# Hybrid layer: mLSTM heads, decay-gated attention, cross-attention, seven-product feed-forward

A Trainium2 kernel in Tile, and a series of changes to it. Each change is traced through the code, then its result is given.

The kernel splits fp32 operands into a high and a low F32R part and forms most products from three matmuls (`mm3`). The mLSTM heads run first. The eight attention heads then run as a software pipeline of `slot` calls: each slot transposes and applies older values, takes a row maximum, exponentiates, and issues one new score part, while `filler` spends a budget of matmul steps on the projections listed in `units`. Buffers come from tags with fixed slot counts, such as seven `act`, five `w4`, two `wr` and three `wh`, and three `sc` banks in PSUM. The framework derives semaphores from tile accesses and frees a slot after its last accessor. `in_order` adds dependencies so that the work of a slot on each compute engine keeps the order of the code.

## The inputs

The reference program's inputs, by name, type and shape:

~~~text
x: float32 [1, 1024, 1024]
mem: float32 [1, 256, 1024]
ln1: float32 [1, 1024]
w_in: float32 [1, 1024, 3600]
ml_conv_w: float32 [1, 4, 1024]
ml_conv_b: float32 [1, 1024]
ml_b_i: float32 [1, 4]
ml_b_f: float32 [1, 4]
ml_norm: float32 [1, 512]
fx_b_f: float32 [1, 8]
w_out: float32 [1, 1024, 1024]
ln_x: float32 [1, 1024]
ln_mem: float32 [1, 1024]
w_xq: float32 [1, 1024, 1024]
w_xkv: float32 [1, 1024, 2048]
w_xo: float32 [1, 1024, 1024]
ln2: float32 [1, 1024]
w_ff1: float32 [1, 1024, 4096]
w_ff2: float32 [1, 4096, 1024]
ln_f: float32 [1024]
~~~

## The kernel

This version passes the check below. Parts that the changes do not touch are left out, as marked.

~~~python
from contextlib import ExitStack, contextmanager
import numpy as np
import concourse.bass as bass
import concourse.tile as tile
from concourse import mybir
from concourse._compat import with_exitstack
F32 = mybir.dt.float32
F32R = mybir.dt.float32r
AF = mybir.ActivationFunctionType
ALU = mybir.AluOpType
PSUM = bass.MemoryType.PSUM
DRAM = bass.MemoryType.DRAM
COMPUTE = (mybir.EngineType.PE, mybir.EngineType.Activation, mybir.EngineType.DVE, mybir.EngineType.Pool)
P = 128
T = 1024
TH = 512
D = 1024
KT = D // P
NM = 256
MLH = 4
FXH = 8
FXD = 64
XH = 4
DFF = 4096
KX = 1
CA, CB = {0: (2, 2), 1: (1, 2), 2: (1, 4)}[KX]
EPS = 1e-6
BIG = 1e30
# ... lines 29 to 35 left out
def hybrid_layer(ctx: ExitStack, tc: tile.TileContext, a: dict, out: bass.AP):
    nc = tc.nc
    v, s, g = nc.vector, nc.scalar, nc.gpsimd
    pool = ctx.enter_context(tc.tile_pool(name="sb", bufs=1))
    psum = ctx.enter_context(tc.tile_pool(name="ps", bufs=1, space=PSUM))
    dram = ctx.enter_context(tc.tile_pool(name="dr", bufs=1, space=DRAM))
    count = [0]
    def name(tag):
        count[0] += 1
        return f"{tag}_{count[0]}"
    def sb(tag, shape, bufs, dt=F32):
        return pool.tile(shape, dt, tag=tag, name=name(tag), bufs=bufs)
    def act(dt=F32R):
        return sb("act", [P, 8, TH], 7, dt)
    def quarters(dt=F32):
        t = act(dt).rearrange("p (i a) b -> p i (a b)", i=4)
        return [t[:, i] for i in range(4)]
    BUFS = dict(a=1, b=2, c=2, d=2, e=2, f=2, p=2, y=1)
    def w4(shape=(P, 1024), dt=F32):
        t = sb("w4", [P, 1024], 5, dt)[: shape[0]]
        return t.rearrange("p (a b) -> p a b", b=shape[2]) if len(shape) == 3 else t
    def z4():
        return sb("z4", [P, T + 3], 2)
    def w2(tag, n=512, dt=F32, p=P):
        return sb("r_" + tag, [P, 512], BUFS[tag], dt)[:p, :n]
    def col(tag, n=1, bufs=3):
        return sb("c_" + tag, [P, 8], bufs)[:, :n]
    PBUFS = dict(sc=3, mm=1, m2=1, tp=2, ov=1)
    def ps_tile(tag):
        return psum.tile([P, 512], F32, tag=tag, name=name(tag), bufs=PBUFS[tag])
    def sc():
        return ps_tile("sc")
    def tp():
        return ps_tile("tp")
    def ov_():
        return ps_tile("ov")
    turn = [0]
    banks = ["mm", "tp", "m2", "tp"]
    def mm():
        tag = banks[turn[0] % len(banks)]
        turn[0] += 1
        return ps_tile(tag)
    def const(n, shape, dt=F32):
        return pool.tile(shape, dt, tag=n, name=n, bufs=1)
# ... lines 80 to 93 left out
    vec = const("vec", [P, a["vec"].shape[1]])
    def split(hi, lo, src, scale=None):
        if scale is None:
            s.activation(hi, src, AF.Copy)
            return v.tensor_tensor(out=lo, in0=src, in1=hi.bitcast(F32), op=ALU.subtract)
        else:
            s.activation(hi, src, AF.Copy, scale=scale)
            return v.scalar_tensor_tensor(out=lo, in0=src, scalar=scale, in1=hi.bitcast(F32), op0=ALU.mult, op1=ALU.subtract)
# ... lines 102 to 104 left out
    def in_order():
# ... lines 106 to 109 left out
        for i in traced[start:]:
            if i.engine not in COMPUTE:
                continue
            if i.engine in last_of:
                tc.add_manual_dep(
# ... lines 115 to 120 left out
    def rotate(*tags):
        spare[tags] = spare.get(tags, -1) + 1
        return w2(tags[spare[tags] % len(tags)])
    def weights(src, n=1024):
        return weight_parts(weight_load(src, n))
    last_raw = []
    def weight_load(src, n=1024):
        raw = sb("wr", [P, 1024], 2)[:, :n]
        last_raw[:] = [load(raw, src)]
        return raw
    def weight_parts(raw):
        n = raw.shape[1]
        hi = sb("wh", [P, 1024], 3, F32R)[:, :n]
        lo = sb("wl", [P, 1024], 3, F32R)[:, :n]
        split(hi, lo, raw)
        return hi, lo
    def mm3(ps, w, x, first, last, more=False):
        nc.tensor.matmul(ps, w[1], x[0], start=first, stop=False, skip_group_check=more)
        nc.tensor.matmul(ps, w[0], x[1], start=False, stop=False, skip_group_check=more)
        nc.tensor.matmul(ps, w[0], x[0], start=False, stop=last, skip_group_check=more)
    def both(pair, f):
        return f(pair[0]), f(pair[1])
    def rsqrt_guess(out_, sums, scale, n, over=None):
        var = col("var", n)
        if over is None:
# ... lines 146 to 151 left out
    def rsqrt_begin(out_, var, n):
        y = col("y", n)
        g.tensor_tensor(out=y, in0=var, in1=half[:, :n], op=ALU.pow)
        return lambda: refine(out_, var, y, n)
    def refine(out_, var, y, n):
        t = col("t", n)
        v.tensor_tensor(out=t, in0=y, in1=y, op=ALU.mult)
        v.scalar_tensor_tensor(out=t, in0=t, scalar=-0.5, in1=var, op0=ALU.mult, op1=ALU.mult)
        v.scalar_tensor_tensor(out=out_, in0=t, scalar=1.5, in1=y, op0=ALU.add, op1=ALU.mult)
    def rsqrt_cols(*args):
        rsqrt_guess(*args)()
    def spread(ps, cols, n):
        for t in range(n):
            nc.tensor.matmul(ps[:, t * P : (t + 1) * P], cols[:, t : t + 1].broadcast_to([P, P]), ident, start=True, stop=True)
    def sum_cols(ps, src, n):
        for t in range(n):
            nc.tensor.matmul(ps[:, t : t + 1], src[:, t * P : (t + 1) * P], ones, start=True, stop=True)
    def square_sum(acc, x, first, by=s, add=v):
# ... lines 170 to 174 left out
        if not first:
            add.tensor_tensor(out=acc, in0=sq, in1=acc, op=ALU.add)
    def rsqrt_sums(acc, r, nt, parts=1, bank=None, over=None, how=rsqrt_cols):
        ps = (bank or ov_)()
        for t in range(nt):
# ... lines 180 to 183 left out
    rowd = dram.tile([4, T], F32, name="rowd")
    def to_row(dst, cols, n, at, bank=None):
        ps = (bank or ov_)()
        nc.tensor.transpose(ps[:n, :P], cols, ident)
        s.activation(dst[:n, :P], ps[:n, :P], AF.Copy)
        load(at.rearrange("o (t q) -> (o t) q", t=n), dst[:n, :P])
        w = min(dst.shape[1], n * P)
        return load(dst, at[:, :w].broadcast_to([P, w]))
    row = const("row", [P, T])
    rcol = const("rcol", [P, 8])
    def proj(w, x, tiles, kn=KT, order=None, into=None):
        wv = both(w, lambda t: t.rearrange("p (k c) -> p k c", k=kn))
        for half, n in order or [(hf, n) for n in range(tiles) for hf in range(2)]:
# ... lines 197 to 200 left out
    VEC = {}
# ... lines 202 to 205 left out
    kxd = dram.tile([XH, P, 2, 2, NM], F32, name="kxd")
    vxd = dram.tile([XH, P, 2, 2, NM], F32, name="vxd")
    hmd = dram.tile([P, 2, KT, NM], F32, name="hmd")
# ... lines 209 to 234 left out
    def mv_of(hd, t):
        return mv[hd // 2][:, t, hd % 2 * 256 : hd % 2 * 256 + 256]
    def mv_sink(t, c, ps):
        o = mv[c][:, t].rearrange("p (h e c) -> p h e c", h=2, e=2)
        split(o[:, :, 0], o[:, :, 1], ps.rearrange("p (h c) -> p h c", h=2), rcol[:, t : t + 1])
    def load_x(hf, i):
        for k in range(4 * i, 4 * i + 4):
            load(xs[hf][k], a["x"][:, k, hf * TH : hf * TH + TH])
    def load_x(hf, k):
        load(xs[hf][k], a["x"][:, k, hf * TH : hf * TH + TH])
# ... lines 245 to 256 left out
    GC = 16
    WV = 256 + GC
# ... lines 259 to 261 left out
    def cut_x(hf, k, n=1):
        for c in range(0, TH, TH // n):
            c = slice(c, c + TH // n)
            split(h[hf][0][:, k, c], h[hf][1][:, k, c], xs[hf][k][:, c], vec[:, VEC["ln1"] + k :][:, 0:1])
    def first_values(hf, k, ts):
        w = both(ws[k // 3], lambda z: z[:, k % 3])
        for t in ts:
            mm3(tiles[hf][t], both(h[hf], lambda z: z[:, k, t * P : (t + 1) * P]), w, k == 0, k == KT - 1)
    def cut_w(k):
        w = both(ws[k // 3], lambda z: z[:, k % 3, :256])
        split(*w, raws[k // 4][:, k % 4 * 256 : k % 4 * 256 + 256])
    def cut_gates(i):
        w = both(ws[i], lambda z: z[:, :, 256:])
        split(*w, wg_raw[:, 3 * i : min(3 * i + 3, KT)])
    wide = [w4() for _ in range(3)]
    pairs_ = lambda hf, k: (xa, xb)[hf][:, k - 1 : k + 1].rearrange("p a b -> p (a b)")
    def square_to(t, hf, k):
        s.activation(t, pairs_(hf, k), AF.Square)
    def add_to(t, u):
        return v.tensor_tensor(out=t, in0=t, in1=u, op=ALU.add)
    small = w4()
    GW = 12
    z, e, q, lf = (small[:, i:j].rearrange("p (t c) -> p t c", c=c) for i, j, c in ((0, 128, GC), (128, 224, GW), (224, 320, GW), (320, 416, GW)))
    def first_sink(hf, t):
        ps = tiles[hf][t]
        mv_sink(4 * hf + t, 0, ps[:, :256])
        v.tensor_scalar(out=z[:, 4 * hf + t], in0=ps[:, 256:], scalar1=rcol[:, 4 * hf + t : 4 * hf + t + 1], scalar2=None, op0=ALU.mult)
# ... lines 289 to 330 left out
    def row_first():
        to_row(row, rcol, 8, rowd[0:1])
# ... lines 333 to 348 left out
    rows = dram.tile([MLH, T], F32, name="rows")
    left = dram.tile([MLH, TH], F32, name="left")
    gcol = const("gcol", [P, 8, MLH])
    emc = const("emc", [P, 8, MLH])
    decay = dram.tile([2, 2, GW, T], F32, name="decay")
# ... lines 354 to 377 left out
    def gate_cols():
# ... lines 379 to 384 left out
        for sign in range(2):
            split(cut[0], cut[1], cum, 1.0 - 2.0 * sign)
            for p_ in range(2):
                load(decay[sign, p_], cut[p_].bitcast(F32))
    def token_major(w_src, sink, cs=(0, 1), between={}):
        for c in cs:
            ws = [both(weights(w_src[c, i]), lambda t: t.rearrange("p (k c) -> p k c", k=4)) for i in range(2)]
            for t in range(8):
                if t in between:
                    between[t]()
                hf, tt = divmod(t, 4)
                ps = mm()[:, 0:256]
                for k in range(KT):
                    x = both(h[hf], lambda z: z[:, k, tt * P : (tt + 1) * P])
                    mm3(ps, x, both(ws[k // 4], lambda z: z[:, k % 4]), k == 0, k == KT - 1)
                sink(t, c, ps)
    def conv_silu(n, hi, lo):
        w = weights(a["w_in"][n])
        z = z4()
# ... lines 404 to 413 left out
        v.scalar_tensor_tensor(out=y, in0=t, scalar=1.0, in1=y, op0=ALU.add, op1=ALU.mult)
        split(hi, lo, y, 0.5)
        return y
    def carried(hd, y):
        cols = col("m", 8, 1)
        m0, m1, n_ = (cols[:, i : i + 1] for i in range(3))
        load(m0, rows[hd : hd + 1, TH - 1 : TH].broadcast_to([P, 1]))
        kw = w2("b")
        load(kw, left[hd : hd + 1].broadcast_to([P, TH]))
        v.scalar_tensor_tensor(out=kw, in0=y[:, :TH], scalar=0.5 * float(P) ** -0.5, in1=kw, op0=ALU.mult, op1=ALU.mult, accum_out=n_)
        kt = mm() if hd else ov_()
        for j in range(4):
            nc.tensor.transpose(kt[:, j * P : (j + 1) * P], kw[:, j * P : (j + 1) * P], ident)
        kh, kl = w2("d", dt=F32R), w2("e", dt=F32R)
        split(kh, kl, kt)
        ps = mm()
        for j in range(4):
            for t in (kl, kh):
                nc.tensor.matmul(ps[:, 0:256], t[:, j * P : (j + 1) * P], mv_of(hd, j), start=j == 0 and t is kl, stop=j == 3 and t is kh)
        c32 = w2("c", P)
        s.activation(c32, ps[:, P : 2 * P], AF.Copy)
        v.tensor_tensor(out=c32, in0=ps[:, 0:P], in1=c32, op=ALU.add)
        c2 = w2("p", 2 * P, F32R)
        hi, lo = c2[:, 0:P], c2[:, P:]
        v.tensor_scalar(out=n_, in0=n_, scalar1=0.5, scalar2=None, op0=ALU.mult)
        v.tensor_scalar(out=m1, in0=m0, scalar1=-1.0, scalar2=None, op0=ALU.mult)
        split(hi, lo, c32)
        return m1, (hi, lo), n_
    def carry(hd, q, y, m1, c, n_):
        e = w2("c")
        load(e, rows[hd : hd + 1, TH:].broadcast_to([P, TH]))
        s.activation(e, e, AF.Exp, bias=m1)
        ps = mm()
        mm3(ps, c, both(q, lambda t: t[:, TH:]), True, True)
        num, den = w2("f"), w2("b")
        v.tensor_tensor(out=num, in0=ps, in1=e, op=ALU.mult)
        v.scalar_tensor_tensor(out=den, in0=y[:, TH:], scalar=n_, in1=e, op0=ALU.mult, op1=ALU.mult)
        return num, den
    mix = dram.tile([2, 2, P, KT, TH], F32, name="mix")
    facd = dram.tile([MLH, T], F32, name="facd")
    def ml_head(hd, q, k, og, num1, den1):
# ... lines 455 to 458 left out
        for hf in range(2):
            nmb = w2("a")
            load(nmb, rows[hd : hd + 1, hf * TH : hf * TH + TH].broadcast_to([P, TH]))
            num = ov_()
            acc = den1 if hf else w2("b")
            last = 4 * hf + 3
            for j in range(4 * hf, last + 1):
                d0 = j - 4 * hf
                c0 = min(d0 * P, 256)
                sp = sc()
                ks = both(k, lambda z: z[:, j * P : (j + 1) * P])
                mm3(sp[:, c0:], ks, both(q, lambda z: z[:, hf * TH + c0 : hf * TH + TH]), True, True)
                wt = acc if j == 0 else w2("c")
                s.activation(wt[:, c0:], nmb[:, c0:], AF.Exp, bias=gcol[:, j, hd : hd + 1])
# ... lines 473 to 479 left out
                vj = mv_of(hd, j)
                mm3(num[:, c0:], (vj[:, :P], vj[:, P:]), (wh[:, c0:], wl[:, c0:]), d0 == 0, j == last)
            sq = w2("c")
            if hf:
                nsb = num1
                v.tensor_tensor(out=nsb, in0=num, in1=nsb, op=ALU.add)
                s.activation(sq, nsb, AF.Square)
            else:
                nsb = w2("f")
                s.activation(nsb, num, AF.Copy)
                s.activation(sq, num, AF.Square)
            ps = sc()
            sum_cols(ps[:, 0:4], acc, 4)
            sum_cols(ps[:, 4:8], sq, 4)
            s.activation(dens[:, 4 * hf : 4 * hf + 4], ps[:, 0:4], AF.Abs)
            v.tensor_copy(sqs[:, 4 * hf : 4 * hf + 4], ps[:, 4:8])
            nums.append(nsb)
        v.tensor_tensor(out=dens, in0=dens, in1=emc[:, :, hd], op=ALU.max)
        rd = col("rd", 8)
        v.reciprocal(rd, dens)
        v.tensor_tensor(out=sqs, in0=sqs, in1=rd, op=ALU.mult)
        v.tensor_tensor(out=sqs, in0=sqs, in1=rd, op=ALU.mult)
        rsqrt_cols(fac, sqs, 1.0 / P, 8)
        v.tensor_tensor(out=fac, in0=fac, in1=rd, op=ALU.mult)
        yield
        for hf in range(2):
            fb = w2("a")
            at = facd[hd : hd + 1]
            if hf == 0:
                to_row(fb, fac, 8, at, sc)
            else:
                load(fb, at[:, TH:].broadcast_to([P, TH]))
            yield
            y = nums[hf]
            v.scalar_tensor_tensor(out=y, in0=y, scalar=vec[:, VEC["ml_norm"] + hd : VEC["ml_norm"] + hd + 1], in1=fb, op0=ALU.mult, op1=ALU.mult)
            v.scalar_tensor_tensor(out=y, in0=og[:, hf * TH : hf * TH + TH], scalar=1.0, in1=y, op0=ALU.add, op1=ALU.mult)
            yh, yl = w2("y", dt=F32R), y.bitcast(F32R)
            split(yh, yl, y, 0.5)
            load(mix[hf, 0, :, hd], yh.bitcast(F32))
            load(mix[hf, 1, :, hd], yl.bitcast(F32))
    fqk = dram.tile([2, 2, 4, P, T], F32, name="fqk")
    def fx_project(which, n):
        w = weights(a["w_in"][12 + 4 * which + n])
        for _, hf, ps in proj(w, h, 1):
            lo = w2("p")
            v.scalar_tensor_tensor(out=lo, in0=ps, scalar=1.0 if which else FXD ** -0.5, in1=row[:, hf * TH : hf * TH + TH], op0=ALU.mult, op1=ALU.mult)
            hi = w2("p", dt=F32R)
            split(hi, lo.bitcast(F32R), lo)
            load(fqk[which, 0, n, :, hf * TH : hf * TH + TH], hi.bitcast(F32))
            load(fqk[which, 1, n, :, hf * TH : hf * TH + TH], lo)
    fvd = dram.tile([FXH, P, 8, 2 * FXD], F32, name="fvd")
    def fv_sink(t, c, ps):
        o = rotate("b", "p", "c").bitcast(F32R).rearrange("p (h e c) -> p h e c", h=4, e=2)
        split(o[:, :, 0], o[:, :, 1], ps.rearrange("p (h c) -> p h c", h=4), rcol[:, t : t + 1])
        load(fvd[4 * c : 4 * c + 4, :, t].rearrange("h p c -> p h c"), o.bitcast(F32).rearrange("p h e c -> p h (e c)"))
    closing = iter(())
    def ml_project(hd):
        qk = quarters(F32R) if hd % 2 else [w4(dt=F32R) for _ in range(4)]
        q, k = qk[:2], qk[2:]
        yk = conv_silu(MLH + hd, *k)
        next(closing, None)
        fx_project(0, hd)
        next(closing, None)
        state = carried(hd, yk)
        next(closing, None)
        yq = conv_silu(hd, *q)
        fx_project(1, hd)
# ... lines 547 to 552 left out
        return q, k, og, *sums
    banks[:] = ["tp", "m2", "tp", "sc", "mm", "sc", "sc"]
    turn[0] = 0
    token_major(a["w_mv"], mv_sink, (1,), {2: row_first, 4: gate_rows})
    gate_cols()
    banks[:] = ["mm", "tp", "m2", "tp"]
    closing = mem_prepare()
    ready = ml_project(0)
    for hd in range(MLH):
        closing = ml_head(hd, *ready)
        next(closing)
        if hd < MLH - 1:
            ready = ml_project(hd + 1)
    stacks = []
    for _ in range(2):
        t = act().rearrange("p a b -> p (a b)").rearrange("p (i c) -> p i c", i=4)
        g.memset(t[0:FXD, 2:4].bitcast(F32), 0.0)
        g.memset(t[32:34, 2].bitcast(F32), 1.0)
# ... lines 571 to 573 left out
    def fx_load(hd):
        n, e = divmod(hd, 2)
        hs = stacks[hd % 2]
        rng = slice(e * FXD, e * FXD + FXD)
        lo_, up = slice(0, FXD), slice(FXD, P)
        for rows_, i, which, part in ((lo_, 0, 0, 0), (up, 0, 0, 1), (lo_, 1, 1, 0), (up, 1, 1, 0), (up, 2, 0, 0), (up, 3, 1, 1)):
            coming.append((hs[rows_, i], fqk[which, part, n, rng, :]))
        for at_, i, sign in ((0, 2, 0), (32, 3, 1)):
            coming.append((hs[at_ : at_ + 2, i], decay[sign, :, MLH + hd, :]))
    def fx_step():
        if coming:
            dst, src = coming.pop(0)
            load(dst.bitcast(F32), src)
    masks = []
    def mask():
        while masks:
            nc.tensor.matmul(masks.pop(0), identb, causal, start=False, stop=True)
    class Tile:
        def __init__(self, hd, i, pt):
            self.hd, self.i, self.pt = hd, i, pt
            self.wid = (i + 1) * P
            step = 384 if self.wid == 640 else TH
            self.parts = [(c0, min(c0 + step, self.wid)) for c0 in range(0, self.wid, step)]
            self.mxs, self.dens = col("mx", 2), col("den", 2)
            self.ps = []
        def score(self, e):
            qs, kh, qs2, kl = (stacks[self.hd % 2][:, i] for i in range(4))
            it = slice(self.i * P, self.wid)
            c0, c1 = self.parts[e]
            c2 = max(c1, c0 + 256)
            sp = sc()
            nc.tensor.matmul(sp[:, : c2 - c0], qs2[:, it], kl[:, c0:c2], start=True, stop=False)
            nc.tensor.matmul(sp[:, : c2 - c0], qs[:, it], kh[:, c0:c2], start=False, stop=c1 < self.wid)
            if c1 == self.wid:
                masks.append(sp[:, c1 - c0 - P : c1 - c0])
            self.ps.append(sp[:, : c1 - c0])
        def top(self, e):
            v.tensor_reduce(out=self.mxs[:, e : e + 1], in_=self.ps[e], axis=mybir.AxisListType.X, op=ALU.max, negate=True)
            if e:
                v.tensor_tensor(out=self.mxs[:, 1:2], in0=self.mxs[:, 0:1], in1=self.mxs[:, 1:2], op=ALU.min)
        def exp(self, e):
            s.activation(self.pt[:, slice(*self.parts[e])], self.ps[e], AF.Exp, bias=self.mxs[:, e : e + 1], accum_out=self.dens[:, e : e + 1])
            if e:
                s.activation(self.mxs[:, 0:1], self.mxs[:, 0:1], AF.Exp, bias=self.mxs[:, 1:2], scale=-1.0)
        def scale(self):
            den = self.dens[:, 0:1]
            if len(self.parts) > 1:
                v.scalar_tensor_tensor(out=den, in0=den, scalar=self.mxs[:, 0:1], in1=self.dens[:, 1:2], op0=ALU.mult, op1=ALU.add)
            v.reciprocal(den, den)
            for e, c in enumerate(self.parts):
                x = self.pt[:, slice(*c)]
                g.tensor_scalar(out=x, in0=x, scalar1=den, scalar2=self.mxs[:, 0:1] if e + 1 < len(self.parts) else 1.0, op0=ALU.mult, op1=ALU.mult)
    cut_turn = [0]
    class Values:
        def __init__(self, hd, hf, j, pts, fv, ov):
            self.hd, self.hf, self.j, self.pts, self.fv, self.ov = hd, hf, j, pts, fv, ov
            self.d0 = max(0, j - 4 * hf)
            self.last = j == 4 * hf + 3
        def turn(self):
            self.ps = tp()
            for d in range(self.d0, 4):
                nc.tensor.transpose(self.ps[:, d * P : (d + 1) * P], self.pts[d][:, self.j * P : (self.j + 1) * P], ident)
                mask()
# ... lines 637 to 649 left out
        def add(self):
            c0 = min(self.d0 * P, 256)
            for t in self.p[::-1]:
                nc.tensor.matmul(self.ov[:, c0:], self.fv[:, self.j], t[:, c0:], start=self.j == 0 and t is self.p[1], stop=self.last and t is self.p[0])
    om = {}
    def fx_close(hd, hf, ov):
# ... lines 656 to 661 left out
    def fx_store(hd, hf):
        hi, lo = w2("y", dt=F32R), om[hf].bitcast(F32R)
        split(hi, lo, om[hf])
        load(mix[hf, 0, :, MLH + hd // 2], hi.bitcast(F32))
        load(mix[hf, 1, :, MLH + hd // 2], lo.bitcast(F32))
    rooms = {}
    def score_parts():
        for hd in range(FXH):
            for hf in range(2):
                if hf:
                    t = act(F32).rearrange("p a b -> p (a b)").rearrange("p (i c) -> p i c", i=4)
                    rooms[hd, hf] = [t[:, d, : (5 + d) * P] for d in range(4)]
                else:
                    t = [w4((P, 2, TH)) for _ in range(2)]
                    rooms[hd, hf] = [t[d // 2][:, d % 2, : (1 + d) * P] for d in range(4)]
                for d in range(4):
                    x = Tile(hd, 4 * hf + d, rooms[hd, hf][d])
                    for e in range(len(x.parts)):
                        yield x, e
            if hd + 2 < FXH:
                fx_load(hd + 2)
    def fv_load(hd):
        t = w4((P, 8, P), F32R)
        load(t.bitcast(F32), fvd[hd])
        return t
    def value_steps():
        fvs = {0: fv_load(0)}
        for hd in range(FXH):
            for hf in range(2):
                ov = ov_()
                for j in range(4 * hf + 4):
                    yield Values(hd, hf, j, rooms[hd, hf], fvs[hd], ov)
                del rooms[hd, hf]
                if hf == 0 and hd + 1 < FXH:
                    fvs[hd + 1] = fv_load(hd + 1)
            del fvs[hd]
    x1d = dram.tile([2, P, KT, TH], F32, name="x1d")
    def mix_load(k0, k1, hf):
        t = act().rearrange("p (e k) c -> p e k c", e=2)
        for p_ in range(2):
            load(t[:, p_, : k1 - k0].bitcast(F32), mix[hf, p_, :, k0:k1])
        return [(t[:, 0, k], t[:, 1, k]) for k in range(k1 - k0)]
    def mix_tile(k, hf):
        t = z4()[:, :T].bitcast(F32R).rearrange("p (e c) -> p e c", e=2)
        for p_ in range(2):
            load(t[:, p_].bitcast(F32), mix[hf, p_, :, k])
        return t[:, 0], t[:, 1]
    def out_proj(w_src, src, hf, sink):
        kn = len(src)
        per = w_src.shape[2] // (kn * P)
        for n in range(KT):
            if n % per == 0:
                w = both(weights(w_src[n // per], kn * per * P), lambda t: t.rearrange("p (k c) -> p k c", k=kn))
            at_ = n % per * P
            ps = mm()
            for k in range(kn):
                mm3(ps, both(w, lambda t: t[:, k, at_ : at_ + P]), src[k], k == 0, k == kn - 1)
            sink(n, hf, ps)
    late = []
    def token_unit(c):
        def run(ws):
            ws = [both(w, lambda t: t.rearrange("p (k c) -> p k c", k=4)) for w in ws]
            for t in range(8):
                hf, tt = divmod(t, 4)
                ps = mm()[:, :256]
                for k in range(KT):
                    x = both(h[hf], lambda z: z[:, k, tt * P : (tt + 1) * P])
                    mm3(ps, x, both(ws[k // 4], lambda z: z[:, k % 4]), k == 0, k == KT - 1)
                    yield 1.5, k == KT - 1, lambda t=t, ps=ps: fv_sink(t, c, ps)
        return [a["w_fv"][c, i] for i in range(2)], run
    def key_unit(n):
        def run(ws):
            w = both(ws[0], lambda t: t.rearrange("p (k c) -> p k c", k=KT))
            ps = mm()
            for k in range(KT):
                mm3(ps[:, :NM], both(w, lambda t: t[:, k]), (hm[:, 0, k], hm[:, 1, k]), k == 0, k == KT - 1)
                yield 1.5, k == KT - 1, lambda: sink(ps)
        def sink(ps):
            t = rotate("p", "a").rearrange("p (e c) -> p e c", e=2)
            v.tensor_tensor(out=t[:, 1], in0=ps[:, :NM], in1=row_m, op=ALU.mult)
            def store():
                split(t[:, 0].bitcast(F32R), t[:, 1].bitcast(F32R), t[:, 1])
                load(kxd[n // 2, :, :, n % 2], t)
            return store
        return [a["w_xk"][n]], run
    def value_unit(hd):
        def run(ws):
            ws = [both(w, lambda t: t.rearrange("p (k c) -> p k c", k=4)) for w in ws]
            for t in range(2):
                ps = mm()[:, :NM]
                for k in range(KT):
                    x = (hm[:, 0, k, t * P : (t + 1) * P], hm[:, 1, k, t * P : (t + 1) * P])
                    mm3(ps, x, both(ws[k // 4], lambda z: z[:, k % 4]), k == 0, k == KT - 1)
                    yield 1.5, k == KT - 1, lambda: sink(t, ps)
        def sink(t, ps):
            o = rotate("p", "a").bitcast(F32R).rearrange("p (e c) -> p e c", e=2)
            split(o[:, 0], o[:, 1], ps, rcol_m[:, t : t + 1])
            load(vxd[hd, :, :, t], o.bitcast(F32))
        return [a["w_xv"][hd, i] for i in range(2)], run
    mixes = {}
    def out_unit(hf, n):
        def run(ws):
            if n == 0 and hf == 0 or n == 4 and hf == 0:
                mixes[n // 4] = mix_load(0, MLH, n // 4) + [mix_tile(k, n // 4) for k in range(MLH, MLH + KX)]
            x = rotate("p", "b", "a", "p", "b")
            load(x, a["x"][:, n, hf * TH : hf * TH + TH])
            w = both(ws[0], lambda t: t.rearrange("p (k c) -> p k c", k=MLH + KX))
            ps = mm()
            for k in range(MLH + KX):
                mm3(ps, both(w, lambda t: t[:, k]), mixes[hf][k], k == 0, k == MLH + KX - 1)
                yield 3.0, k == MLH + KX - 1, lambda: sink(x, ps)
        def sink(x, ps):
            v.tensor_tensor(out=x, in0=ps, in1=x, op=ALU.add)
            load(x1d[hf, :, n], x)
        return [a["w_out_a"][n]], run
    units = [token_unit(c) for c in range(2)]
    for n in range(XH):
        units += [key_unit(2 * n), value_unit(n), key_unit(2 * n + 1)]
    units += [out_unit(hf, n) for hf in range(2) for n in range(KT)]
    sources = [(u, src) for u, (srcs, _) in enumerate(units) for src in srcs]
    raws_, cuts_, halves = [], {}, [0]
    def raw_load():
        n = len(raws_)
        if n < len(sources):
            src = sources[n][1]
            raw = sb("wr", [P, 1024], 2)[:, : src.shape[-1]]
            last_raw[:] = [load(raw, src)]
            raws_.append(raw)
    def cut_half():
        n, e = divmod(halves[0], 2)
        raw = raws_[n]
        c = raw.shape[-1]
        if e == 0:
            cuts_.setdefault(sources[n][0], []).append(tuple(sb(t, [P, 1024], 3, F32R)[:, :c] for t in ("wh", "wl")))
        hi, lo = cuts_[sources[n][0]][-1]
        c = slice(e * c // 2, (e + 1) * c // 2)
        s.activation(hi[:, c], raw[:, c], AF.Copy)
        (v if e else g).tensor_tensor(out=lo[:, c], in0=raw[:, c], in1=hi[:, c].bitcast(F32), op=ALU.subtract)
        halves[0] += 1
        if e:
            raw_load()
    def cut_for(u, most=99):
        while most and halves[0] < 2 * len(sources) and sources[halves[0] // 2][0] <= u:
            cut_half()
            most -= 1
    now = [0]
    def filler():
        for u, (srcs, run) in enumerate(units):
            now[0] = u
            cut_for(u)
            yield from run(cuts_.pop(u))
    parts, steps_, fill = score_parts(), value_steps(), filler()
    scored, exped, adds, ended = [], [], [], []
    spent = [0.0]
    LAG, LEAD_ = 2, 13
    stores, topped = [], []
    def slot(values, until):
        with in_order():
            todo_ = late[:]
            late.clear()
            closing = bool(ended)
            while ended:
                fx_close(*ended[0])
                hd, hf, _ = ended.pop(0)
                if hd % 2:
                    stores.append((hd, hf, True))
            x = next(steps_, None) if values else None
            if x:
                x.turn()
            mask()
            while adds and not closing and len(adds) >= (LAG if x else 1):
                y = adds.pop(0)
                y.add()
                if y.last:
                    ended.append((y.hd, y.hf, y.ov))
                    break
            tops = scored[:]
            scored.clear()
            for t, e in tops:
                t.top(e)
            if x:
                x.cut()
                adds.append(x)
            exps = topped[:]
            topped[:] = tops
            for t, e in exps:
                t.exp(e)
            while exped:
                exped.pop(0).scale()
            exped.extend(t for t, e in exps if e == len(t.parts) - 1)
            fx_step()
            part = next(parts, None)
            if part:
                part[0].score(part[1])
                scored.append(part)
            late.extend(filter(None, [f() for f in todo_]))
            if stores and stores[0][2]:
                stores[0] = (*stores[0][:2], False)
            elif stores:
                fx_store(*stores.pop(0)[:2])
            while spent[0] < until:
                step = next(fill, None)
                if step is None:
                    break
                spent[0] += step[0]
                if step[1]:
                    late.append(step[2])
                    break
            n, e = divmod(halves[0], 2)
            if until and n < len(sources) and (e or sum(u >= now[0] for u, _ in sources[:n]) < 3):
                cut_half()
        return x
    fx_load(0)
    fx_load(1)
    while coming:
        fx_step()
    raw_load()
    raw_load()
    EXTRA = 16 - LEAD_ - 1
    TOKEN, RATE, DELAY = 12.0, 3.6, 3
    for i in range(LEAD_):
        slot(False, TOKEN * (i + 1))
        if i in (1, 6, 11):
            next(closing, None)
    n = 0
    while slot(True, TOKEN * min(LEAD_ + n + 1, 16) + max(n - EXTRA - DELAY, 0) * RATE):
        if n == EXTRA:
            hm = act().rearrange("p a b -> p (a b)").rearrange("p (e k c) -> p e k c", e=2, k=KT)
            load(hm.bitcast(F32), hmd)
            banks[:] = ["mm", "m2"]
        n += 1
    while adds or late or ended or stores:
        n += 1
        slot(False, 16 * TOKEN + (n - EXTRA - DELAY) * RATE)
    for step in fill:
        n, e = divmod(halves[0], 2)
        if n < len(sources) and (e or sum(u >= now[0] for u, _ in sources[:n]) < 3):
            cut_half()
        if step[1]:
            (step[2]() or (lambda: None))()
    banks[:] = ["mm", "tp", "m2", "tp"]
    mix_fx = [mix_load(MLH + KX, KT, 0)]
    h2 = []
    mix_done = []
    for hf in range(2):
        hi, lo = act(), act()
        acc = w2("b")
        def full_sink(n, hf, ps):
            t = rotate("p", "d", "e")
            with tc.issue_after(last_raw[0].ins):
                got = load(t, x1d[hf, :, n])
            if hf == 0 and n == 1:
                with tc.issue_after(got.ins):
                    mix_fx.append(mix_load(MLH + KX, KT, 1))
            v.tensor_tensor(out=t, in0=ps, in1=t, op=ALU.add)
            done = load(x1d[hf, :, n], t)
            split(hi[:, n], lo[:, n], t, vec[:, VEC["ln_x"] + n :][:, 0:1])
            square_sum(acc, t, n == 0)
            if hf == 1 and n == KT - 3:
                mix_done.append(done)
            if hf and n == 2:
                rsqrt_sums(acc0, rcol[:, 0:4], 4)
            if hf and n == 4:
                row_second(0)
        def row_second(hf):
            at = slice(hf * TH, hf * TH + TH)
            to_row(row[:, at], rcol[:, 4 * hf : 4 * hf + 4], 4, rowd[2:3, at])
        out_proj(a["w_out_b"], mix_fx[hf], hf, full_sink)
        h2.append((hi, lo))
        acc0 = acc
    def cross_head(hd, hf, oh, ol):
        q = []
        for kk in range(2):
            t = [rotate(*tags).bitcast(F32R) for tags in ((("b",), ("c",)), (("p",), ("a", "y")))[kk]]
            for _, _, ps in proj(weights(a["w_xq"][2 * hd + kk]), h2, 1, order=[(hf, 0)], into=ps_tile(("mm", "m2")[kk])):
                split(*t, ps, 1.0 / 16.0)
            q.append(t)
# ... lines 939 to 948 left out
        for i in range(4):
            sp = sps[i // 2]
            for kk in range(2):
                mm3(sp[:, i % 2], both(q[kk], lambda z: z[:, i * P : (i + 1) * P]), (kx[:, 0, kk], kx[:, 1, kk]), kk == 0, kk == 1)
            if i % 2:
                v.tensor_reduce(out=mxc[:, i - 1 : i + 1], in_=sp, axis=mybir.AxisListType.X, op=ALU.max, negate=True)
                v.tensor_tensor(out=mxc[:, i - 1 : i + 1], in0=mxc[:, i - 1 : i + 1], in1=rcol[:, 4 * hf + i - 1 : 4 * hf + i + 1], op=ALU.mult)
        for i in range(4):
            s.activation(pr[:, i], sps[i // 2][:, i % 2], AF.Exp, bias=mxc[:, i : i + 1], scale=rcol[:, 4 * hf + i : 4 * hf + i + 1], accum_out=den[:, i : i + 1])
        v.reciprocal(rden, den)
        for i in range(4):
            g.tensor_scalar(out=pr[:, i], in0=pr[:, i], scalar1=rden[:, i : i + 1], scalar2=1.0, op0=ALU.mult, op1=ALU.mult)
        yield
        for m in range(2):
            ps = tp()
# ... lines 964 to 966 left out
        for kk in range(2):
            n = 2 * hd + kk
            ov = ov_()
            for m in range(2):
                mm3(ov, both(vx_parts, lambda z: z[:, m, kk * P : (kk + 1) * P]), pts[m], m == 0, m == 1)
            split(oh[:, n], ol[:, n], ov)
    x2d = dram.tile([P, KT // 2, 2, 2, TH], F32, name="x2d")
# ... lines 974 to 983 left out
    NB = 8
    ORDER = ("11", "t1", "t3", "t2", "21", "t4", "22")
    right = [dram.tile([7, P, 2, 2, TH], F32, name=f"right{b}") for b in range(NB - 1)]
    plain = dram.tile([4, P, 2, 2, TH], F32, name="plain")
    cycle = ("sc", "mm", "tp", "sc", "m2", "tp", "sc", "ov")
    def bank():
        turn[0] += 1
        return ps_tile(cycle[turn[0] % 8])
    def sub(out_, x, y, by=v):
        by.tensor_tensor(out=out_, in0=x, in1=y, op=ALU.subtract)
    def h_tile():
        t = act()
        return t[:, 0:4], t[:, 4:8]
    H = {}
    def raw_pair(p_, n0, n1):
        raws = [sb("wr", [P, 1024], 2) if p_ % 2 else z4()[:, :1024] for _ in range(2)]
        for raw, n in zip(raws, (n0, n1)):
            load(raw, a["w_ff1"][n])
        return raws
    todo = [(b, k, 4 * b + k, 4 * b + 2 + k) for b in range(NB) for k in range(2)]
    cuts = {}
    def left_up(p_, group):
# ... lines 1006 to 1008 left out
        x11, x12, x21, x22 = r1[:, :TH], r1[:, TH:], r2[:, :TH], r2[:, TH:]
        hi, lo = (sb(t, [P, 1024], 3, F32R) for t in ("wh", "wl"))
        if group < 2:
            split(hi, lo, (r1, r2)[group])
# ... lines 1013 to 1030 left out
    RIGHTS = {1: "11", 2: "21", 5: "t1", 6: "t2", 3: "22", 7: "t3", 4: "t4"}
    NP = len(todo)
# ... lines 1033 to 1037 left out
    GROUP = {1: 0, 2: 0, 5: 1, 6: 1, 7: 2, 3: 2}
# ... lines 1039 to 1043 left out
    LEAD = 5
    def prepare(at):
        while prep and first[prep[0]] <= at + LEAD:
            left_up(*prep.pop(0))
    def cut_h(c, hf, ks=range(4)):
        k0 = 4 if c in ("21", "22", "t4") else 0
        for k in ks:
            ins = split(H[c][0][:, k], H[c][1][:, k], ys[hf][k0 + k])
        return ins
# ... lines 1053 to 1106 left out
    def third(k):
        y12, y22 = parts[1][k], parts[3][k]
        sub(y12, y22, y12)
        cut_h("t3", 1, (k,))
    def fourth(k):
        y11, y21 = parts[0][k], parts[2][k]
        sub(y21, y21, y11)
        cut_h("t4", 0, (k,))
    rest = [lambda k=k: cut_h("22", 1, (k,)) for k in range(4)] + [lambda k=k: third(k) for k in range(4)] + [lambda k=k: fourth(k) for k in range(4)]
    def squared(x, y):
        s.activation(x, y, AF.Relu)
        s.activation(x, x, AF.Square)
    unused = []
    class Pair:
        def __init__(self, p_):
            self.p_ = p_
            self.u, self.t = {}, {}
        def add(self, out_, ps, x):
            v.tensor_tensor(out=out_, in0=ps, in1=x, op=ALU.add)
        def run(self, i, l):
            r = H[RIGHTS[i]]
            at_ = {1: "a", 2: "a", 5: "c", 3: "c", 6: "b", 7: "b", 4: "b"}[i]
            if i in (1, 5, 6):
                setattr(self, at_, bank())
            ps = getattr(self, at_)
            for k in range(4):
                mm3(ps, both(l, lambda t: t[:, k]), both(r, lambda t: t[:, k]), i in (1, 5, 6) and k == 0, k == 3, True)
            u = self.u
            if i == 1:
                self.p1 = w2("p") if self.p_ > 1 else row[:, TH * (self.p_ % 2) :][:, :TH]
                s.activation(self.p1, ps, AF.Copy)
            elif i == 2:
                u["11"] = rotate("a", "y") if self.p_ > 1 else w2("p")
                squared(u["11"], ps)
            elif i == 5:
                if self.p_ == NP - 1:
                    u["22"] = unused.pop()
                else:
                    t = w4()
                    u["22"], self.t1 = t[:, :TH], t[:, TH:]
                    if self.p_ == NP - 2:
                        unused.append(self.t1)
                self.add(u["22"], ps, self.p1)
            elif i in (6, 3):
                if "12" not in u:
                    u["12"] = w2("f")
                    self.add(u["12"], ps, self.p1)
                else:
                    self.add(u["12"], ps, u["12"])
                    squared(u["12"], u["12"])
            elif i == 7:
                self.add(u["22"], ps, u["22"])
                squared(u["22"], u["22"])
            elif i == 4:
                u["21"] = self.p1
                self.add(u["21"], ps, u["21"])
                squared(u["21"], u["21"])
    def put(dst, x):
        hi = w2("d", dt=F32R)
        split(hi, x.bitcast(F32R), x)
        load(dst[0], hi.bitcast(F32))
        load(dst[1], x)
# ... lines 1169 to 1172 left out
        def one():
            sub(t1, u12, u11)
            load(to("11")[1], u11)
# ... lines 1176 to 1181 left out
        def four():
            sub(t[4], t[2], u["21"])
            put(to("21"), u["21"])
# ... lines 1185 to 1187 left out
    def put_plain(k, pair):
        f = lambda i, hf: lambda: put([plain[2 * i + k, :, p_, hf] for p_ in range(2)], pair.u[f"{i + 1}{hf + 1}"])
        return [f(i, hf) for hf in range(2) for i in range(2)]
# ... lines 1191 to 1249 left out
    SEVEN = (1, 5, 7, 6, 2, 4, 3)
# ... lines 1251 to 1261 left out
    def split_whole():
        while whole:
            hi, lo = whole.pop(0)
            split(hi, lo, lo.bitcast(F32))
    x2 = []
    def x2_load(m):
        if m % 2 == 0:
            x2.append(act(F32).rearrange("p (m i h) c -> p m i h c", m=2, i=2))
        load(x2[m // 2][:, m % 2], x2d[:, m])
# ... lines 1271 to 1279 left out
    def distances(op, m):
        x = x2[m // 2][:, m % 2]
        for i, hf in ((0, 1), (1, 0)):
            g.tensor_tensor(out=x[:, i, hf], in0=x[:, i, hf], in1=x[:, 1, 1], op=op)
# ... lines 1284 to 1352 left out
    def next_bank():
        turn[0] += 1
        return ps_tile(tags[turn[0] % 7])
# ... lines 1356 to 1418 left out
def kernel(**inputs):
# ... lines 1420 to 1423 left out
    aps = {n: nc.dram_tensor(n, x.shape, mybir.dt.from_np(x.dtype), kind="ExternalInput").ap() for n, x in arrays.items()}
    out = nc.dram_tensor("out", [P, KT, T], F32, kind="ExternalOutput").ap()
# ... lines 1426 to 1431 left out
~~~

## The check

Each version is built for the chip and then run in the instruction-level simulator with its race detector on. The run must end, and the outputs must be finite and agree with the reference within bounds. A version can fail by a data race (a PSUM bank conflict among them), a semaphore race, a deadlock, NaN or inf, wrong values, a read of memory that it has not written, or a refusal by the build. The simulator fills memory that was never written with NaN and refuses most reads of bytes that still belong to an earlier tile. Tile gives a tile its slot at its first write; tiles of one tag take their slots in the order in which the code first writes them, while other ready work may be reordered; a deadlock over slots is found when the kernel is built.

## Change 1, to the kernel above

~~~diff
--- before.py
+++ after.py
@@ -774,7 +774,7 @@
             v.tensor_tensor(out=x, in0=ps, in1=x, op=ALU.add)
             load(x1d[hf, :, n], x)
         return [a["w_out_a"][n]], run
-    units = [token_unit(c) for c in range(2)]
+    units = [token_unit(1)]
     for n in range(XH):
         units += [key_unit(2 * n), value_unit(n), key_unit(2 * n + 1)]
     units += [out_unit(hf, n) for hf in range(2) for n in range(KT)]
@@ -877,14 +877,17 @@
         fx_step()
     raw_load()
     raw_load()
-    EXTRA = 16 - LEAD_ - 1
+    START = 8
+    EXTRA = 8 + START - LEAD_ - 1
     TOKEN, RATE, DELAY = 12.0, 3.6, 3
     for i in range(LEAD_):
-        slot(False, TOKEN * (i + 1))
-        if i in (1, 6, 11):
+        if i == START:
+            token_major(a["w_fv"], fv_sink, (0,), {4: lambda: next(closing, None)})
+        slot(False, TOKEN * max(i - START + 1, 0))
+        if i in (1, 11):
             next(closing, None)
     n = 0
-    while slot(True, TOKEN * min(LEAD_ + n + 1, 16) + max(n - EXTRA - DELAY, 0) * RATE):
+    while slot(True, TOKEN * min(LEAD_ - START + n + 1, 8) + max(n - EXTRA - DELAY, 0) * RATE):
         if n == EXTRA:
             hm = act().rearrange("p a b -> p (a b)").rearrange("p (e k c) -> p e k c", e=2, k=KT)
             load(hm.bitcast(F32), hmd)
@@ -892,7 +895,7 @@
         n += 1
     while adds or late or ended or stores:
         n += 1
-        slot(False, 16 * TOKEN + (n - EXTRA - DELAY) * RATE)
+        slot(False, 8 * TOKEN + (n - EXTRA - DELAY) * RATE)
     for step in fill:
         n, e = divmod(halves[0], 2)
         if n < len(sources) and (e or sum(u >= now[0] for u, _ in sources[:n]) < 3):
~~~

The change computes the first half of the `w_fv` values with a `token_major` call before lead slot 8, leaves one `token_unit`, and starts filler work at that slot. Two things are to be checked: whether every `fvd` head is written before its `fv_load`, and whether `token_major` can get `wr` slots while the two tiles from `raw_load` await their `cut_half`.

`fv_sink` stores into `fvd[4 * c : 4 * c + 4, :, t]`. The call with `(0,)` writes heads 0 to 3 for all eight `t` ahead of lead slot 8, and `fv_load(0)` runs in the first `slot(True, ...)`. `token_unit(1)` has 64 steps of 1.5, so 12.0 per slot gives one `t` per slot from lead slot 8 to n = 2. Its last sink falls at n = 3, and `fv_load(4)` at n = 40. Every head is written before its load.

Tag `wr` has two slots, and both `raw_load()` calls fill them before the loop. For i below 8 `until` is 0, so no slot reaches `cut_half`. At i = 8 `token_major` asks for a third `wr` tile through `weight_load`. Its load needs `raws_[0]` or `raws_[1]` released, and their only readers are `cut_half` calls traced later.

Such a `cut_half` first writes a `wh` tile, which must follow the `wh` tiles of `token_major` in code order. The first of those is split from the third `wr` tile. The split waits for the load, the cut for the split, the release for the cut, and the load for the release: a deadlock, with `h` still to be read and `hm` left without an `act` slot.

Verdict: it deadlocks.

Result: the version deadlocked.

~~~text
DeadlockException: Deadlock detected!
Tile wr_527_3264 (needed by I-3265, InstDMACopy from kernel.py::129) is waiting for a slot of tag 'wr' of pool 'sb' (bufs=2); all of that tag's slots are held by wr_500_3187, wr_501_3189.
Tile act_608_3891 (needed by I-3892, InstDMACopy from kernel.py::893) is waiting for a slot of tag 'act' of pool 'sb' (bufs=7); all of that tag's slots are held by act_3_88, act_498_3162, act_499_3166, act_4_89, act_518_3234, act_5_90, act_6_91.
If the tiles on a line above must be live at the same time, raise bufs= for their tag or give some of them another tag.
  line 1429, in kernel: with tile.TileContext(nc, schedule_with_timeline_sim=True) as tc:
~~~

## Change 2, to the kernel above

~~~diff
--- before.py
+++ after.py
@@ -502,18 +502,20 @@
         rsqrt_cols(fac, sqs, 1.0 / P, 8)
         v.tensor_tensor(out=fac, in0=fac, in1=rd, op=ALU.mult)
         yield
+        end = hd == MLH - 1
+        fbs = [w2("a"), w2("d")] if end else [None, None]
+        at = facd[hd : hd + 1]
         for hf in range(2):
-            fb = w2("a")
-            at = facd[hd : hd + 1]
+            fb = fbs[hf] or w2("a")
             if hf == 0:
                 to_row(fb, fac, 8, at, sc)
-            else:
-                load(fb, at[:, TH:].broadcast_to([P, TH]))
+            if hf != end:
+                load(fbs[1] or fb, at[:, TH:].broadcast_to([P, TH]))
             yield
             y = nums[hf]
             v.scalar_tensor_tensor(out=y, in0=y, scalar=vec[:, VEC["ml_norm"] + hd : VEC["ml_norm"] + hd + 1], in1=fb, op0=ALU.mult, op1=ALU.mult)
             v.scalar_tensor_tensor(out=y, in0=og[:, hf * TH : hf * TH + TH], scalar=1.0, in1=y, op0=ALU.add, op1=ALU.mult)
-            yh, yl = w2("y", dt=F32R), y.bitcast(F32R)
+            yh, yl = w2("e" if end and hf else "y", dt=F32R), y.bitcast(F32R)
             split(yh, yl, y, 0.5)
             load(mix[hf, 0, :, hd], yh.bitcast(F32))
             load(mix[hf, 1, :, hd], yl.bitcast(F32))
@@ -610,7 +612,7 @@
         def top(self, e):
             v.tensor_reduce(out=self.mxs[:, e : e + 1], in_=self.ps[e], axis=mybir.AxisListType.X, op=ALU.max, negate=True)
             if e:
-                v.tensor_tensor(out=self.mxs[:, 1:2], in0=self.mxs[:, 0:1], in1=self.mxs[:, 1:2], op=ALU.min)
+                v.tensor_scalar(out=self.mxs[:, 1:2], in0=self.mxs[:, 1:2], scalar1=self.mxs[:, 0:1], scalar2=None, op0=ALU.min)
         def exp(self, e):
             s.activation(self.pt[:, slice(*self.parts[e])], self.ps[e], AF.Exp, bias=self.mxs[:, e : e + 1], accum_out=self.dens[:, e : e + 1])
             if e:
@@ -774,7 +776,7 @@
             v.tensor_tensor(out=x, in0=ps, in1=x, op=ALU.add)
             load(x1d[hf, :, n], x)
         return [a["w_out_a"][n]], run
-    units = [token_unit(c) for c in range(2)]
+    units = []
     for n in range(XH):
         units += [key_unit(2 * n), value_unit(n), key_unit(2 * n + 1)]
     units += [out_unit(hf, n) for hf in range(2) for n in range(KT)]
@@ -796,7 +798,7 @@
         hi, lo = cuts_[sources[n][0]][-1]
         c = slice(e * c // 2, (e + 1) * c // 2)
         s.activation(hi[:, c], raw[:, c], AF.Copy)
-        (v if e else g).tensor_tensor(out=lo[:, c], in0=raw[:, c], in1=hi[:, c].bitcast(F32), op=ALU.subtract)
+        g.tensor_tensor(out=lo[:, c], in0=raw[:, c], in1=hi[:, c].bitcast(F32), op=ALU.subtract)
         halves[0] += 1
         if e:
             raw_load()
@@ -875,24 +877,25 @@
     fx_load(1)
     while coming:
         fx_step()
+    for i in range(LEAD_):
+        slot(False, 0)
+        if i in (1, 11):
+            next(closing, None)
+    token_major(a["w_fv"], fv_sink, between={4: lambda: next(closing, None)})
+    hm = act().rearrange("p a b -> p (a b)").rearrange("p (e k c) -> p e k c", e=2, k=KT)
+    load(hm.bitcast(F32), hmd)
+    banks[:] = ["mm", "m2"]
     raw_load()
     raw_load()
-    EXTRA = 16 - LEAD_ - 1
-    TOKEN, RATE, DELAY = 12.0, 3.6, 3
-    for i in range(LEAD_):
-        slot(False, TOKEN * (i + 1))
-        if i in (1, 6, 11):
-            next(closing, None)
+    RATE, DELAY = 3.6, 3
     n = 0
-    while slot(True, TOKEN * min(LEAD_ + n + 1, 16) + max(n - EXTRA - DELAY, 0) * RATE):
-        if n == EXTRA:
-            hm = act().rearrange("p a b -> p (a b)").rearrange("p (e k c) -> p e k c", e=2, k=KT)
-            load(hm.bitcast(F32), hmd)
-            banks[:] = ["mm", "m2"]
+    while slot(True, max(n - DELAY, 0) * RATE):
         n += 1
+        if n == 2:
+            cut_for(0)
     while adds or late or ended or stores:
         n += 1
-        slot(False, 16 * TOKEN + (n - EXTRA - DELAY) * RATE)
+        slot(False, (n - DELAY) * RATE)
     for step in fill:
         n, e = divmod(halves[0], 2)
         if n < len(sources) and (e or sum(u >= now[0] for u, _ in sources[:n]) < 3):
~~~

The change computes all `w_fv` values with `token_major` after the lead slots, moves the `hm` and first raw loads behind it, re-buffers the last `ml_head`, and adjusts `top` and `cut_half`. Two things are to be checked: whether `hm` and later `rooms` obtain `act` slots in first-write order, and whether the early load into `fbs[1]` follows the `facd` write and keeps its `d` slot until read.

Tag `act` has seven slots. `h` (two halves, high and low) holds four, `stacks` two, and `rooms[0, 1]`, first written by `exp` in lead slot 6, the seventh. `hm` is next. All remaining reads of `h` are in `token_major(a["w_fv"], ...)`, traced before `hm`, since no unit left in `units` reads `h`. Those matmuls need no new `act` slot, so four come back. `rooms[1, 1]` follows at n = 5. Such a room lives from slot 12·hd + 6 to 12·hd + 24, so two overlap at most. Two stacks, `hm`, two rooms and two `mixes` make seven, which fits.

For hd = 3 `end` is True, so `if hf != end` fires only at hf = 0, after `to_row` has stored 8 × 128 columns to `facd`. The framework tracks that store, and the load of columns 512 to 1023 waits for its completion. The `d` slot of `fbs[1]` is freed only after its reader, the hf = 1 multiply reached at `t` = 4 of the first `token_major` pass. At the second pass `next(closing, None)` returns None. `top` still takes the minimum of the same two columns.

Verdict: it passes the check.

Result: the version passed the check.

## Change 3, to the kernel above

~~~diff
--- before.py
+++ after.py
@@ -774,7 +774,7 @@
             v.tensor_tensor(out=x, in0=ps, in1=x, op=ALU.add)
             load(x1d[hf, :, n], x)
         return [a["w_out_a"][n]], run
-    units = [token_unit(c) for c in range(2)]
+    units = [token_unit(1)]
     for n in range(XH):
         units += [key_unit(2 * n), value_unit(n), key_unit(2 * n + 1)]
     units += [out_unit(hf, n) for hf in range(2) for n in range(KT)]
@@ -877,14 +877,19 @@
         fx_step()
     raw_load()
     raw_load()
-    EXTRA = 16 - LEAD_ - 1
+    START = 8
+    EXTRA = 8 + START - LEAD_ - 1
     TOKEN, RATE, DELAY = 12.0, 3.6, 3
     for i in range(LEAD_):
-        slot(False, TOKEN * (i + 1))
-        if i in (1, 6, 11):
+        if i == START:
+            token_major(a["w_fv"], fv_sink, (0,), {4: lambda: next(closing, None)})
+            raw_load()
+            raw_load()
+        slot(False, TOKEN * max(i - START + 1, 0))
+        if i in (1, 11):
             next(closing, None)
     n = 0
-    while slot(True, TOKEN * min(LEAD_ + n + 1, 16) + max(n - EXTRA - DELAY, 0) * RATE):
+    while slot(True, TOKEN * min(LEAD_ - START + n + 1, 8) + max(n - EXTRA - DELAY, 0) * RATE):
         if n == EXTRA:
             hm = act().rearrange("p a b -> p (a b)").rearrange("p (e k c) -> p e k c", e=2, k=KT)
             load(hm.bitcast(F32), hmd)
@@ -892,7 +897,7 @@
         n += 1
     while adds or late or ended or stores:
         n += 1
-        slot(False, 16 * TOKEN + (n - EXTRA - DELAY) * RATE)
+        slot(False, 8 * TOKEN + (n - EXTRA - DELAY) * RATE)
     for step in fill:
         n, e = divmod(halves[0], 2)
         if n < len(sources) and (e or sum(u >= now[0] for u, _ in sources[:n]) < 3):
~~~

The change moves the first half of the `w_fv` values into a `token_major` call before lead slot 8, follows it with two more `raw_load` calls, and shortens the filler schedule. Two things are to be checked: whether the two `wr` slots filled before `token_major` can be released without any `cut_half` that is ordered after it, and whether `raws_`, four deep by then, fits the `wr` slots and `cut_half` order.

For i from 0 to 7, `TOKEN * max(i - START + 1, 0)` is 0, so these slots run neither the filler nor `cut_half`. The first two `raw_load()` calls have already filled both slots of `wr`. At i = 8 `token_major` runs before the slot and calls `weight_load` for a third `wr` tile. That load waits until `raws_[0]` or `raws_[1]` has been read, and only `cut_half`, traced inside slot 8, reads them.

`cut_half` begins by writing a fresh `wh` tile. `weight_parts` in `token_major` writes its own `wh` tile earlier in the code, and first writes within a tag keep that order. That earlier tile is the split of the third `wr` tile. So the load waits for the cut, the cut for the split, and the split for the load.

`raws_[2]` and `raws_[3]` queue behind the two `token_major` tiles for the same two slots. `cut_half` takes `raws_[n]` with n rising, so the depth of four only delays loads and closes no circle of its own. The first circle is already shut: this `token_major` call never reads `h`, and `hm` later finds seven held `act` slots.

Verdict: it deadlocks.

Result: the version deadlocked.

~~~text
DeadlockException: Deadlock detected!
Tile wr_527_3264 (needed by I-3265, InstDMACopy from kernel.py::129) is waiting for a slot of tag 'wr' of pool 'sb' (bufs=2); all of that tag's slots are held by wr_500_3187, wr_501_3189.
Tile act_610_3895 (needed by I-3896, InstDMACopy from kernel.py::895) is waiting for a slot of tag 'act' of pool 'sb' (bufs=7); all of that tag's slots are held by act_3_88, act_498_3162, act_499_3166, act_4_89, act_518_3234, act_5_90, act_6_91.
If the tiles on a line above must be live at the same time, raise bufs= for their tag or give some of them another tag.
  line 1431, in kernel: with tile.TileContext(nc, schedule_with_timeline_sim=True) as tc:
~~~

## Change 4, on top of change 2

~~~diff
--- before.py
+++ after.py
@@ -515,7 +515,7 @@
             y = nums[hf]
             v.scalar_tensor_tensor(out=y, in0=y, scalar=vec[:, VEC["ml_norm"] + hd : VEC["ml_norm"] + hd + 1], in1=fb, op0=ALU.mult, op1=ALU.mult)
             v.scalar_tensor_tensor(out=y, in0=og[:, hf * TH : hf * TH + TH], scalar=1.0, in1=y, op0=ALU.add, op1=ALU.mult)
-            yh, yl = w2("e" if end and hf else "y", dt=F32R), y.bitcast(F32R)
+            yh, yl = w2("y", dt=F32R), y.bitcast(F32R)
             split(yh, yl, y, 0.5)
             load(mix[hf, 0, :, hd], yh.bitcast(F32))
             load(mix[hf, 1, :, hd], yl.bitcast(F32))
@@ -612,7 +612,7 @@
         def top(self, e):
             v.tensor_reduce(out=self.mxs[:, e : e + 1], in_=self.ps[e], axis=mybir.AxisListType.X, op=ALU.max, negate=True)
             if e:
-                v.tensor_scalar(out=self.mxs[:, 1:2], in0=self.mxs[:, 1:2], scalar1=self.mxs[:, 0:1], scalar2=None, op0=ALU.min)
+                v.tensor_tensor(out=self.mxs[:, 1:2], in0=self.mxs[:, 0:1], in1=self.mxs[:, 1:2], op=ALU.min)
         def exp(self, e):
             s.activation(self.pt[:, slice(*self.parts[e])], self.ps[e], AF.Exp, bias=self.mxs[:, e : e + 1], accum_out=self.dens[:, e : e + 1])
             if e:
@@ -720,17 +720,6 @@
                 mm3(ps, both(w, lambda t: t[:, k, at_ : at_ + P]), src[k], k == 0, k == kn - 1)
             sink(n, hf, ps)
     late = []
-    def token_unit(c):
-        def run(ws):
-            ws = [both(w, lambda t: t.rearrange("p (k c) -> p k c", k=4)) for w in ws]
-            for t in range(8):
-                hf, tt = divmod(t, 4)
-                ps = mm()[:, :256]
-                for k in range(KT):
-                    x = both(h[hf], lambda z: z[:, k, tt * P : (tt + 1) * P])
-                    mm3(ps, x, both(ws[k // 4], lambda z: z[:, k % 4]), k == 0, k == KT - 1)
-                    yield 1.5, k == KT - 1, lambda t=t, ps=ps: fv_sink(t, c, ps)
-        return [a["w_fv"][c, i] for i in range(2)], run
     def key_unit(n):
         def run(ws):
             w = both(ws[0], lambda t: t.rearrange("p (k c) -> p k c", k=KT))
@@ -798,7 +787,7 @@
         hi, lo = cuts_[sources[n][0]][-1]
         c = slice(e * c // 2, (e + 1) * c // 2)
         s.activation(hi[:, c], raw[:, c], AF.Copy)
-        g.tensor_tensor(out=lo[:, c], in0=raw[:, c], in1=hi[:, c].bitcast(F32), op=ALU.subtract)
+        (v if e else g).tensor_tensor(out=lo[:, c], in0=raw[:, c], in1=hi[:, c].bitcast(F32), op=ALU.subtract)
         halves[0] += 1
         if e:
             raw_load()
~~~

The change returns the last `yh` to tag `y`, `top` to `tensor_tensor`, and the second half of `cut_half` to the Vector engine, and deletes `token_unit`. Two things are to be checked: whether the single `y` slot is free of its earlier `mix` store before each new `yh` is written, and whether both engines' halves of `lo` are complete before a matmul reads them.

`BUFS` gives `y` one slot. In `ml_head(3)` the hf = 0 `yh` is written at the `next(closing, None)` of i = 11, and the hf = 1 `yh` at `t` = 4 of the first `token_major` pass. The first tile has three accessors: the `AF.Copy` that writes it, the subtraction that reads it, and the store to `mix[0, 0, :, 3]`. The slot is freed after all three, and the store waits for nothing traced later. The second `yh` therefore starts on a free slot. `fx_store` uses the tag by the same split and store, after both halves are traced.

`cut_half` slices `lo` at c // 2. For 1024 columns GpSimd writes 0 to 511 and the Vector engine 512 to 1023. `cut_for(u)` loops while `sources[halves[0] // 2][0] <= u`, so both halves of every source of unit u are traced before `run(cuts_.pop(u))`. The matmul's tracked dependencies cover both writers. The Trainium skill's page "SBUF — State Buffer" makes the shared port an exclusive lock, which costs time and changes no bytes. `units` starts empty, so nothing calls `token_unit`; the minimum in `top` is unchanged.

Verdict: it passes the check.

Result: the version passed the check.

## Change 5, on top of change 2

~~~diff
--- before.py
+++ after.py
@@ -502,20 +502,18 @@
         rsqrt_cols(fac, sqs, 1.0 / P, 8)
         v.tensor_tensor(out=fac, in0=fac, in1=rd, op=ALU.mult)
         yield
-        end = hd == MLH - 1
-        fbs = [w2("a"), w2("d")] if end else [None, None]
-        at = facd[hd : hd + 1]
         for hf in range(2):
-            fb = fbs[hf] or w2("a")
+            fb = w2("a")
+            at = facd[hd : hd + 1]
             if hf == 0:
                 to_row(fb, fac, 8, at, sc)
-            if hf != end:
-                load(fbs[1] or fb, at[:, TH:].broadcast_to([P, TH]))
+            else:
+                load(fb, at[:, TH:].broadcast_to([P, TH]))
             yield
             y = nums[hf]
             v.scalar_tensor_tensor(out=y, in0=y, scalar=vec[:, VEC["ml_norm"] + hd : VEC["ml_norm"] + hd + 1], in1=fb, op0=ALU.mult, op1=ALU.mult)
             v.scalar_tensor_tensor(out=y, in0=og[:, hf * TH : hf * TH + TH], scalar=1.0, in1=y, op0=ALU.add, op1=ALU.mult)
-            yh, yl = w2("e" if end and hf else "y", dt=F32R), y.bitcast(F32R)
+            yh, yl = w2("y", dt=F32R), y.bitcast(F32R)
             split(yh, yl, y, 0.5)
             load(mix[hf, 0, :, hd], yh.bitcast(F32))
             load(mix[hf, 1, :, hd], yl.bitcast(F32))
@@ -612,7 +610,7 @@
         def top(self, e):
             v.tensor_reduce(out=self.mxs[:, e : e + 1], in_=self.ps[e], axis=mybir.AxisListType.X, op=ALU.max, negate=True)
             if e:
-                v.tensor_scalar(out=self.mxs[:, 1:2], in0=self.mxs[:, 1:2], scalar1=self.mxs[:, 0:1], scalar2=None, op0=ALU.min)
+                v.tensor_tensor(out=self.mxs[:, 1:2], in0=self.mxs[:, 0:1], in1=self.mxs[:, 1:2], op=ALU.min)
         def exp(self, e):
             s.activation(self.pt[:, slice(*self.parts[e])], self.ps[e], AF.Exp, bias=self.mxs[:, e : e + 1], accum_out=self.dens[:, e : e + 1])
             if e:
@@ -776,7 +774,7 @@
             v.tensor_tensor(out=x, in0=ps, in1=x, op=ALU.add)
             load(x1d[hf, :, n], x)
         return [a["w_out_a"][n]], run
-    units = []
+    units = [token_unit(1)]
     for n in range(XH):
         units += [key_unit(2 * n), value_unit(n), key_unit(2 * n + 1)]
     units += [out_unit(hf, n) for hf in range(2) for n in range(KT)]
@@ -798,7 +796,7 @@
         hi, lo = cuts_[sources[n][0]][-1]
         c = slice(e * c // 2, (e + 1) * c // 2)
         s.activation(hi[:, c], raw[:, c], AF.Copy)
-        g.tensor_tensor(out=lo[:, c], in0=raw[:, c], in1=hi[:, c].bitcast(F32), op=ALU.subtract)
+        (v if e else g).tensor_tensor(out=lo[:, c], in0=raw[:, c], in1=hi[:, c].bitcast(F32), op=ALU.subtract)
         halves[0] += 1
         if e:
             raw_load()
~~~

The change restores the earlier `ml_head` buffers, `top` and `cut_half`, and puts `token_unit(1)` first in `units` while the full `token_major` call stays. Two things are to be checked: whether `hm` and the next `rooms` tile can get `act` slots while `token_unit(1)` still has to read `h`, and whether the second write of `fvd` heads 4 to 7 is ordered against each `fv_load` of them.

Seven `act` slots are held by four `h` tiles, two `stacks` and `rooms[0, 1]` when `hm` asks for one. `token_unit(1)` reads `h` from n = 4, when `until` first exceeds 0. `rooms[1, 1]`, scored from n = 3, is first written by `exp` at n = 5, and by code order must follow `hm`.

That `exp` waits, so the scores of n = 3, 4 and 5 keep all three `sc` banks, and the score of n = 6 waits. `in_order` puts the filler matmuls of slot 6, which finish `t` = 0, behind that score, so `h` stays. At n = 7 `turn` does one transpose, then `mask()` on the bank of the n = 6 score, then three more transposes of `rooms[0, 1]`; that tile stays too. The stacks serve later scores. No `act` slot is freed and the circle closes. In slot 5 `cut_half` stands behind the same `exp`, so the next `raw_load` gets no `wr` slot.

Heads 4 to 7 of `fvd` are written by `token_major`, and again by `token_unit(1)` up to n = 31; `fv_load(4)` is traced at n = 40. That order holds, but the build deadlocks.

Verdict: it deadlocks.

Result: the version deadlocked.

~~~text
DeadlockException: Deadlock detected!
Tile act_585_3817 (needed by I-3818, InstDMACopy from kernel.py::884) is waiting for a slot of tag 'act' of pool 'sb' (bufs=7); all of that tag's slots are held by act_3_88, act_498_3162, act_499_3166, act_4_89, act_516_3230, act_5_90, act_6_91.
Tile wr_634_3989 (needed by I-3990, InstDMACopy from kernel.py::788) is waiting for a slot of tag 'wr' of pool 'sb' (bufs=2); all of that tag's slots are held by wr_604_3872, wr_607_3880.
Tile sc_640_4008 (needed by I-4009, InstMatmult from kernel.py::605) is waiting for a slot of tag 'sc' of pool 'ps' (bufs=3); all of that tag's slots are held by sc_619_3920, sc_625_3942, sc_633_3978.
If the tiles on a line above must be live at the same time, raise bufs= for their tag or give some of them another tag.
[cut]
~~~
